# A change to a kernel

A Trainium2 kernel in Tile. Each change is traced through the code before it is run; then its result is given, and at the end why.

## The inputs

From the reference program:

~~~python
D_MODEL = 1024
BATCH = 1
SEQ = 1024
DEPTH = 1
DEC_BATCH = 1
DEC_SEQ = 32
PAST_LEN = 512
CHUNK = 64
N_META = 16
Q_BLOCK = 128
SB_HEADS = 8
SB_HEAD_DIM = 64
SB_WIDTH = SB_HEADS * SB_HEAD_DIM
HG_HEADS = 4
HG_HEAD_DIM = 128
HG_WIDTH = HG_HEADS * HG_HEAD_DIM
D_FF = 2816
EPS = 1e-6
IN_SPLITS = [SB_WIDTH, SB_WIDTH, SB_WIDTH, HG_WIDTH, HG_WIDTH, HG_WIDTH, HG_WIDTH, D_MODEL, D_MODEL]
N_IN = sum(IN_SPLITS)
kernel_name = 'streaming_stickbreak_hgrn2_macaron'
_drawn_inputs = setup_inputs
def setup_inputs(seed: int = 0) -> dict:
    key = jax.random.key(seed)
    ks = jax.random.split(key, 32)
    nrm = lambda k, s, sc: jax.random.normal(k, s, jnp.float32) * sc
    gain = lambda k, s: 1.0 + 0.02 * jax.random.normal(k, s, jnp.float32)
    L_cache = N_META + PAST_LEN
    return {
        'x_prompt': nrm(ks[0], (BATCH, SEQ, D_MODEL), 1.0),
        'x_sample': nrm(ks[1], (DEC_BATCH, DEC_SEQ, D_MODEL), 1.0),
        'cache_sb_k': nrm(ks[2], (DEPTH, DEC_BATCH, L_cache, SB_HEADS, SB_HEAD_DIM), 1.0),
        'cache_sb_v': nrm(ks[3], (DEPTH, DEC_BATCH, L_cache, SB_HEADS, SB_HEAD_DIM), 1.0),
        'state_hgrn': nrm(ks[4], (DEPTH, DEC_BATCH, HG_HEADS, HG_HEAD_DIM, HG_HEAD_DIM), 0.5),
        'meta_tokens': nrm(ks[5], (N_META, D_MODEL), 1.0),
        'ffn1_norm': gain(ks[6], (DEPTH, D_MODEL)),
        'ffn1_w_gate': nrm(ks[7], (DEPTH, D_MODEL, D_FF), D_MODEL ** -0.5),
        'ffn1_w_up': nrm(ks[8], (DEPTH, D_MODEL, D_FF), D_MODEL ** -0.5),
        'ffn1_w_down': nrm(ks[9], (DEPTH, D_FF, D_MODEL), D_FF ** -0.5),
        'mix_norm': gain(ks[10], (DEPTH, D_MODEL)),
        'w_in': nrm(ks[11], (DEPTH, D_MODEL, N_IN), D_MODEL ** -0.5),
        'b_gate': nrm(ks[12], (DEPTH, 2 * D_MODEL), 0.02),
        'hg_lb_logits': nrm(ks[13], (DEPTH + 1, HG_WIDTH), 0.1),
        'hg_out_norm': gain(ks[14], (DEPTH, HG_WIDTH)),
        'w_branch_a': nrm(ks[15], (DEPTH, SB_WIDTH, D_MODEL), SB_WIDTH ** -0.5),
        'w_branch_b': nrm(ks[16], (DEPTH, HG_WIDTH, D_MODEL), HG_WIDTH ** -0.5),
        'w_out': nrm(ks[17], (DEPTH, D_MODEL, D_MODEL), D_MODEL ** -0.5),
        'ffn2_norm': gain(ks[18], (DEPTH, D_MODEL)),
        'ffn2_w_gate': nrm(ks[19], (DEPTH, D_MODEL, D_FF), D_MODEL ** -0.5),
        'ffn2_w_up': nrm(ks[20], (DEPTH, D_MODEL, D_FF), D_MODEL ** -0.5),
        'ffn2_w_down': nrm(ks[21], (DEPTH, D_FF, D_MODEL), D_FF ** -0.5),
        'final_norm': gain(ks[22], (D_MODEL,)),
    }
def setup_inputs(seed=0):
    import zlib
    import numpy as np
    out = dict(_drawn_inputs(seed))
    spreads = {}
    factors = {'ffn1_norm': 5.47,
     'b_gate': 22.554,
     'hg_out_norm': 64.0,
     'ffn2_norm': 8.0,
     'final_norm': 7.965,
     'cache_sb_k': 8.0,
     'cache_sb_v': 6.738}
    for name, (base, spread) in spreads.items():
        noise = np.random.default_rng([zlib.crc32(name.encode()), seed]).standard_normal(out[name].shape)
        drawn = base * np.exp(spread * noise) if base else spread * noise
        out[name] = __import__('jax').numpy.asarray(drawn.astype(out[name].dtype))
    for name, factor in factors.items():
        out[name] = (out[name] * factor).astype(out[name].dtype)
    return out
~~~

## The kernel

This version passes the check below. Parts that the changes do not touch are left out, as marked.

~~~python
from contextlib import ExitStack
import numpy as np
import concourse.bass as bass
import concourse.tile as tile
from concourse import mybir
from concourse._compat import with_exitstack
F32 = mybir.dt.float32
F32R = mybir.dt.float32r
BF16 = mybir.dt.bfloat16
AF = mybir.ActivationFunctionType
ALU = mybir.AluOpType
AX = mybir.AxisListType
P = 128
D = 1024
KC = D // P
N_META = 16
SEQ = 1024
NS = 32
T = N_META + SEQ + NS
SAMP0 = N_META + SEQ
TT = ((0, 400), (400, 384), (784, 288))
TD = ((16, 384), (400, 384), (784, 288))
TW = 400
# ... lines 24 to 28 left out
D_FF = 2816
FC = D_FF // P
# ... lines 31 to 39 left out
GW = 384
LEVELS = (64, 32, 16, 8, 4, 2, 1)
NF = len(LEVELS) - 1
def _constants():
    ident = np.eye(P, dtype=np.float32)
    ones = np.ones((P, P), np.float32)
# ... lines 46 to 50 left out
    for L in LEVELS[2:]:
        same = (s[:, None] // (2 * L)) == (s[None, :] // (2 * L))
        left = (s[:, None] // L) % 2 == 0
        right = (s[None, :] // L) % 2 == 1
        masks.append((same & left & right).astype(np.float32))
    masks.append(np.eye(BL, dtype=np.float32))
    masks = np.tile(np.stack(masks, 1).reshape(BL, NF * BL), (4, 1))
    return np.ascontiguousarray(
        np.concatenate([ident, ones, causal, sample, masks], 1))
C_ID, C_ON, C_CA, C_SM, C_HG, C_END = 0, 128, 256, 384, 416, 416 + NF * BL
BANKS = {"mm": 2, "z": 4, "tr": 1, "o": 1}
def rev(ap):
    last = ap.ap[-1]
    return bass.AP(ap.tensor, ap.offset + (last[1] - 1) * last[0],
                   [list(x) for x in ap.ap[:-1]] + [[-last[0], last[1]]])
@with_exitstack
def tile_encoder_step(ctx, tc, x_prompt, x_sample, cache_k, cache_v, state_hgrn, meta_tokens,
# ... lines 68 to 72 left out
    V, A, G = nc.vector, nc.scalar, nc.gpsimd
    class InOrder:
        on, last = False, None
        def queue(self, made):
            if self.on:
                if self.last is not None:
                    tc.add_manual_dep(made.ins, self.last.name, order, reason="order")
                self.last = made.ins
            return made
        def matmul(self, *args, **more):
            return self.queue(nc.tensor.matmul(*args, **more))
        def transpose(self, *args, **more):
            return self.queue(nc.tensor.transpose(*args, **more))
    PE = InOrder()
# ... lines 87 to 93 left out
    def act(out, in_, func, **more):
        i = A.activation(out, in_, func, **more).ins
        tc.add_manual_dep(i, table["set"].name, order, reason="table")
        table["used"].append(i)
    base = ctx.enter_context(tc.tile_pool(name="base", bufs=1))
    wp = ctx.enter_context(tc.tile_pool(name="wp", bufs=3))
    banks = {}
    def psum(kind):
        if "pool" in banks:
            banks.pop("pool").__exit__(None, None, None)
        if kind is not None:
# ... lines 105 to 113 left out
        return banks["of"].tile([P, 512], F32, tag=tag, name=f"ps_{tag}", bufs=BANKS[tag])
    def two_banks(tag):
        return banks["of"].tile([P, 2, 512], F32, tag=tag, name=tag, bufs=2 if tag == "pu" else 1)
# ... lines 117 to 123 left out
    ones = cst[:, C_ON:C_ON + P]
    gains = base.tile([P, 3, KC], F32, name="gains")
# ... lines 126 to 133 left out
    class Wide:
        def __init__(self, tag, dt):
            self.tiles = [base.tile([P, KC, max(n, SLOTS[j] * QW // 2)], dt, tag=f"{tag}{j}", name=f"{tag}{j}")
                          for j, (_, n) in enumerate(TT)]
        def __getitem__(self, key):
            p, k, s = key
            for tile_, (t0, n) in zip(self.tiles, TT):
# ... lines 141 to 144 left out
    def weights(parts, own=None):
        raw = wp.tile([P, D], F32, tag="raw", name="raw", bufs=2)
# ... lines 147 to 156 left out
        if own is None:
            hi = wp.tile([P, D], F32R, tag="whi", name="whi")
# ... lines 159 to 162 left out
        V.tensor_tensor(lo, raw, hi.bitcast(F32), op=ALU.subtract)
        return hi, lo
    mark = [None]
    def products(ps, n, terms):
        last = len(terms) - 1
        for j, (wh, wl, xh, xl) in enumerate(terms):
            PE.matmul(ps[:, :n], wh, xh, start=(j == 0), stop=False)
            PE.matmul(ps[:, :n], wh, xl, start=False, stop=False)
            mark[0] = PE.matmul(ps[:, :n], wl, xh, start=False, stop=(j == last)).ins
    def ktile(w, k):
        return w[:, k * P:(k + 1) * P]
    def split(dst_h, dst_l, src):
        A.activation(dst_h, src, AF.Copy)
        V.tensor_tensor(dst_l, src, dst_h.bitcast(F32), op=ALU.subtract)
    width = [TW]
    homes = {"junk": ("ms", 1), "diag": ("ys", 1)}
# ... lines 179 to 206 stand in the diff
            waiting.pop(0)()
    def scale_rows(pool, ps, R, t0, n, eng=G):
        s = slice(t0, t0 + n)
        ms = pool.tile([P, width[0]], F32, tag="ms", name="ms", bufs=1)[:, :n]
        y = pool.tile([P, width[0]], F32, tag="ys", name="ys", bufs=1)[:, :n]
        A.activation(ms, ps[:, :n], AF.Identity, scale=1.0 / D, bias=epsb)
        act(y, ms, AF.Ln)
        act(y, y, AF.Exp, scale=-0.5)
        eng.tensor_tensor(ms, ms, y, op=ALU.mult)
        eng.tensor_tensor(ms, ms, y, op=ALU.mult)
        eng.tensor_scalar(ms, ms, -0.5, 1.5, op0=ALU.mult, op1=ALU.add)
        eng.tensor_tensor(R[:, s], y, ms, op=ALU.mult)
    def chunks(acc, t0, n):
        return [acc[:, k, t0:t0 + n] for k in range(KC)]
# ... lines 221 to 224 left out
    x1_dram = dram.tile([P, KC, T], F32, name="x1_dram")
    gate_dram = dram.tile([16, P, T], F32, name="gate_dram")
    x0_dram = dram.tile([P, KC, T], F32, name="x0_dram")
    x2_dram = dram.tile([P, KC, T], F32, name="x2_dram")
    mid_dram = [dram.tile([FC // 2, P, 2, 7, 2, qw], F32, name=f"mid{j}_dram") for j, qw in enumerate((QW, QW2))]
# ... lines 230 to 240 left out
    def slots(tag, j, dt, n=None, qw=QW):
        n = SLOTS[j] if n is None else n
        return base.tile([P, n, 4, qw], dt, tag=f"{tag}{j}", name=f"{tag}{j}s")
    def product(ps, w, x, first):
        wh, wl = w
        xh, xl = x
        n = xh.shape[-1]
        for k in range(4):
            for j, (a, b) in enumerate(((wh, xh), (wh, xl), (wl, xh))):
                mark[0] = PE.matmul(ps[:, :n], ktile(a, k), b[:, k, :], start=(first and k == 0 and j == 0),
                                    stop=(k == 3 and j == 2), skip_group_check=True).ins
    class Seven:
        def __init__(self, pool, t0, qw, w_gate, w_up, mids, tags, homes):
            self.pool, self.t0, self.qw, self.w_gate, self.w_up, self.tags = pool, t0, qw, w_gate, w_up, tags
# ... lines 255 to 261 stand in the diff
        def where(self, g, th, b):
            c = self.t0 + (2 * b + th) * self.qw
            return g[:, c:c + self.qw]
        def send(self, i, gs):
            def part(c, th):
                return gs[c][:, self.t0:].rearrange("p (b t n) -> p b t n", b=2, t=2)[:, :, th]
            def away(name, v, left=None, right=None):
                def work():
                    if left is not None:
                        V.tensor_tensor(v, left, right, op=ALU.subtract)
                    at = self.stages.pop(0) if i == FC // 2 - 1 else ("R", "st")[len(self.later) % 2]
                    shape = [P, 2, 2, self.qw]
                    if at == "R":
# ... lines 275 to 280 stand in the diff
                    nc.gpsimd.dma_start(self.mids[i, :, :, NAMES.index(name)], st.bitcast(F32))
                self.later.append(work)
            b11, b12, b21, b22 = (part(c, th) for c in range(2) for th in range(2))
            away("B11", b11)
            away("T1", b11, b12, b11)
            away("B21", b21)
            away("T3", b12, b22, b12)
# ... lines 288 to 296 stand in the diff
        def plain(self, c, before=lambda q: None, after=lambda q: None):
            qw, where = self.qw, self.where
            gw = self.ahead.pop(c) if c in self.ahead else self.block(self.w_gate, c)
            uw = self.block(self.w_up, c)
            g = self.tile("g", [P, T])
            for q in range(4):
                before(q)
                b, th = divmod(q, 2)
                pss = []
                for wh, wl in (gw, uw):
                    ps = bank(rotate=True)
                    for kh in range(2):
                        ks = slice(kh * 512, (kh + 1) * 512)
                        product(ps, (wh[:, ks], wl[:, ks]), self.B[kh, th, b], kh == 0)
                    pss.append(ps)
                after(q)
                silu(where(g, th, b), pss[0][:, :qw])
                V.tensor_tensor(where(g, th, b), pss[1][:, :qw], where(g, th, b), op=ALU.mult)
            self.gs.append(g)
# ... lines 316 to 320 left out
            h = wp.tile([P, D], F32R, tag="whi", name="whi")
# ... lines 322 to 324 left out
        def unit(self, w, i, gs, gate):
            qw, where, hilo, X = self.qw, self.where, self.hilo, self.X
            raws = []
            for x in range(2):
                raw = self.tile("raw2", [P, D]) if x else wp.tile([P, D], F32, tag="raw", name="raw", bufs=2)
                c = 2 * i + x
                nc.sync.dma_start(raw.rearrange("p (k m) -> p k m", k=KC),
                                  w[0][:, c * P:(c + 1) * P].rearrange("(k p) m -> p k m", p=P))
                raws.append(raw)
# ... lines 334 to 337 left out
            V.tensor_tensor(s1, a21, a22, op=ALU.add)
# ... lines 339 to 345 left out
            def out(c, th, b, part, ps):
                to = where(gs[c], th, b)
                if gate:
                    if part is not None:
                        V.tensor_tensor(to, part, ps[:, :qw], op=ALU.add)
                    silu(to, ps[:, :qw] if part is None else to)
                else:
                    if part is not None:
                        V.tensor_tensor(part, part, ps[:, :qw], op=ALU.add)
                    V.tensor_tensor(to, ps[:, :qw] if part is None else part, to, op=ALU.mult)
            parts = [self.tile("s", [P, 4, qw]) for b in range(2)]
            x, y, z = {}, {}, {}
            def first(b):
                x[b] = bank(rotate=True)
                product(x[b], A11, X["B11", b], True)
                A.activation(parts[b][:, 0], x[b][:, :qw], AF.Copy)
# ... lines 362 to 365 left out
            def third(b):
                product(x[b], S2, X["T2", b], False)
                A.activation(parts[b][:, 1], x[b][:, :qw], AF.Copy)
            def fourth(b):
                y[b] = bank(rotate=True)
                product(y[b], S1, X["T1", b], True)
                A.activation(parts[b][:, 2], y[b][:, :qw], AF.Copy)
# ... lines 373 to 377 left out
                out(0, 1, b, parts[b][:, 1], y[b])
            def seventh(b):
                product(x[b], A22, X["T4", b], False)
                out(1, 0, b, None, x[b])
            steps = first, second, third, fourth, fifth, sixth, seventh
            if i == FC // 2 - 1 and not gate:
                for b in range(2):
                    for step in steps:
                        step(b)
            else:
# ... lines 388 to 394 stand in the diff
                self.unit(self.w_gate, i, gs, True)
                self.unit(self.w_up, i, gs, False)
                while self.later:
                    self.later.pop(0)()
                self.send(i, gs)
        class Home:
            def __init__(self, ff, i):
                self.ff, self.i, self.at = ff, i, {}
            def load(self, b):
                ff, j = self.ff, self.i % 3
                tag, n = ((("xh0", 6), ("xh1", 6)), (("xl0", 6), ("xl1", 6)), (("xh2", 4), ("xl2", 4)))[j][b]
                t = base.tile([P, n, 2, ff.qw], F32R, tag=tag, name=f"u_{tag}")
                nc.sync.dma_start(t.bitcast(F32), ff.mids[self.i, :, b, 0:n])
                for x in range(n):
                    self.at[NAMES[x], b] = t[:, x]
            def load_rest(self):
                ff, j = self.ff, self.i % 3
                x = 6 if j < 2 else 4
                for tag, bufs in ff.homes[j]:
                    t = ff.pool.tile([P, 2, 2, ff.qw], F32R, tag=tag, name=f"u_{tag}", bufs=bufs)
                    nc.sync.dma_start(t.bitcast(F32), ff.mids[self.i, :, :, x])
                    for b in range(2):
                        self.at[NAMES[x], b] = t[:, b]
# ... lines 418 to 424 left out
        def lanes(self, w, which, own=None):
            raw = wp.tile([P, D], F32, tag="raw", name="raw", bufs=2)
# ... lines 427 to 443 left out
            V.tensor_tensor(s[:, 2], a21, a22, op=ALU.add)
# ... lines 445 to 450 left out
                sh = wp.tile([P, 4, 2, P], F32R, tag="whi", name="whi")
# ... lines 452 to 456 left out
        def down(self, w, resid, final, after, early):
            qw, last = self.qw, FC // 2 - 1
            accs = [slots("acc", j, F32, None, qw) for j in range(3)]
            self.acc = acc = [accs[m // 3][:, m % 3] for m in range(KC)]
            begun = set()
            class Job:
                def __init__(job, units, mp, b=None):
                    job.units, job.mp, job.b, job.done = units, mp, b, None
                def tile(job, tag):
                    return two_banks(tag) if job.b is None else bank("o" if tag == "pf" else "z")
                def at(job, ps):
                    return ps[:, :, :qw] if job.b is None else ps[:, :qw]
                def product(job, ps, a, x, first):
                    for b in range(2) if job.b is None else (job.b,):
                        to = ps[:, b, :qw] if job.b is None else ps[:, :qw]
                        for u, (unit, W, lane) in enumerate(job.units):
                            (wh, wl), v = W[a], unit.at[x, b]
                            for j, (p, q) in enumerate(((wh, 0), (wh, 1), (wl, 0))):
                                mark[0] = PE.matmul(to, p[:, lane], v[:, q], start=(first and u == 0 and j == 0),
                                                    stop=(u == len(job.units) - 1 and j == 2),
                                                    skip_group_check=True).ins
                def out(job, mh, th, ps):
                    m = 2 * job.mp + mh
                    if job.b is None:
# ... lines 481 to 483 left out
                    if (m, th, job.b) in begun or (m, th, None) in begun or (m, th, 0) in begun and job.b is None:
                        V.scalar_tensor_tensor(to, job.at(ps), 0.5, to, op0=ALU.mult, op1=ALU.add)
                    else:
                        begun.add((m, th, job.b))
                        A.activation(to, job.at(ps), AF.Copy, scale=0.5)
                def p1(job):
# ... lines 490 to 492 left out
                    A.activation(job.at(job.u), job.at(job.v), AF.Copy)
# ... lines 494 to 501 left out
                    job.product(job.u, "S2", "T2", False)
                    job.out(1, 0, job.u)
                def p5(job):
                    job.product(job.f, "A22", "T4", False)
                    job.out(1, 0, job.f)
                def p6(job):
                    job.product(job.u, "S1", "T1", False)
                    job.out(1, 1, job.u)
                def p7(job):
# ... lines 511 to 521 stand in the diff
                    step(job.p1)
                    if before:
                        step(before.p6)
                    step(job.p2)
                    step(job.p4 if job.done == "end" else job.p3)
                    if before:
# ... lines 528 to 533 stand in the diff
                    step(job.p5)
                    before = job
                if before.done != "end":
                    before.p6()
                before.p7()
                while queue:
                    queue.pop(0)()
            units = {}
            def add_residual(m):
                r = self.tile("s", [P, 4, qw])
                nc.sync.dma_start(r.rearrange("p q n -> p (q n)"), resid[:, m, self.t0:])
                V.tensor_tensor(acc[m], acc[m], r, op=ALU.add)
            def sends(n):
                for _ in range(n):
                    self.later.pop(0)()
# ... lines 549 to 554 stand in the diff
            sends(4)
# ... lines 556 to 562 stand in the diff
                for s in range(1, last + 1):
                    for mp in ((0, 1) if s % 2 else (2, 3)):
                        if s == last - 1 and mp == 1 or s == last and mp == 3:
                            continue
                        if mp % 2 == 0 and s < last:
                            units[s + 1] = self.home(s + 1)
                        W = ahead if s == 1 and mp == 0 else self.lanes(w, ((s - 1, mp), (s, mp)))
# ... lines 570 to 576 stand in the diff
            W3 = self.lanes(w, ((last - 1, 3), (last, 3)))
            W1 = self.lanes(w, ((last - 2, 1), (last - 1, 1)))
            W01 = self.lanes(w, ((last, 0), (last, 1)), ("raw2", "s"))
            functions(final)
            if early:
                early()
            jobs = []
            for b in range(2):
                u8, u9, u10 = (units[last - 2 + x] for x in range(3))
                jobs += [Job([(u9, W3, 0), (u10, W3, 1)], 3, b), Job([(u10, W01, 0)], 0, b),
                         Job([(u8, W1, 0), (u9, W1, 1), (u10, W01, 1)], 1, b)]
            jobs[2].done, jobs[5].done = lambda: after(0), "end"
            run(jobs)
            for work in after(1):
                work()
            PE.on, PE.last = False, None
    with tc.tile_pool(name="f1", bufs=2) as pool:
        ff = Seven(pool, 0, QW, ffn1_w_gate, ffn1_w_up, mid_dram[0],
                   dict(g=("g", 4), s=("s", 2), S=("S", 2), raw2=("raw2", 2)),
                   ((("xe2", 1),), (("xe3", 1),), (("xe0", 1), ("xe1", 1), ("st", 1))))
        B, X = ff.B, ff.X
        def f32s(tag, bufs=2):
# ... lines 599 to 609 left out
        G.memset(odds, 0.0)
        rows = []
        for q in range(4):
            for h in range(2):
# ... lines 614 to 616 left out
                rows.append(xt)
# ... lines 618 to 622 left out
        R = base.tile([P, T], F32, tag="R", name="R")
        functions("silu_and_others")
        def scales(tiles):
# ... lines 626 to 628 left out
            for j, xt in enumerate(tiles):
                for h in range(2):
                    junk = temp(pool, "junk")
                    A.activation(junk.bitcast(BF16)[:, :512], xt[:, h * 512:(h + 1) * 512], AF.Square,
                                 accum_out=ss[:, h, j:j + 1])
            ms, y, r1 = ss[:, 0, :m], ss[:, 1, :m], ss[:, 2, :m]
            V.tensor_tensor(ms, ms, y, op=ALU.add)
            V.tensor_scalar(ms, ms, 1.0 / D, EPS, op0=ALU.mult, op1=ALU.add)
            G.tensor_tensor(y, ms, half[:, :m], op=ALU.pow)
            V.tensor_tensor(r1, y, y, op=ALU.mult)
            V.tensor_tensor(ms, ms, r1, op=ALU.mult)
            V.tensor_scalar(ms, ms, -0.5, 1.5, op0=ALU.mult, op1=ALU.add)
            V.tensor_tensor(r1, y, ms, op=ALU.mult)
            return [r1[:, j:j + 1] for j in range(m)]
        def spread(q, r1, odd):
            diag = temp(pool, "diag")
            ps = bank(rotate=True)
            for h in range(2):
                c = slice(h * P, (h + 1) * P)
                G.tensor_scalar(diag[:, c], ident, r1[h], None, op0=ALU.mult)
                PE.matmul(ps[:, c], ones, diag[:, c], start=True, stop=True)
            p, c = slice(32 * q, 32 * q + ODD), slice(2 * P, QW)
            G.tensor_scalar(diag[p, c], ident[p, p], odd[p], None, op0=ALU.mult)
            PE.matmul(ps[:, c], ones[p], diag[p, c], start=True, stop=True)
            A.activation(R[:, q * QW:(q + 1) * QW], ps[:, :QW], AF.Copy)
        hi, lo = ([slots(tag, j, F32R) for j in range(3)] for tag in ("xh", "xl"))
# ... lines 655 to 658 left out
        last = [extra(j, F32) for j in range(2)]
        def value(kh, th, b):
            return last[b] if (kh, th) == (1, 0) else plain[b][:, {(0, 0): 0, (0, 1): 1, (1, 1): 2}[kh, th]]
        def columns(q):
            b, th = divmod(q, 2)
            for kh in range(2):
                x0 = f32s("s")
                v = value(kh, th, b)
                for k in range(4):
# ... lines 668 to 674 left out
                    V.scalar_tensor_tensor(v[:, k], ps[:, :QW], gains[:, 0, 4 * kh + k:4 * kh + k + 1],
                                           R[:, q * QW:(q + 1) * QW], op0=ALU.mult, op1=ALU.mult)
# ... lines 677 to 703 left out
        def columns_ahead(q):
            if q == 0:
                r = scales(rows[0:2] + [odds])
                found.append(r[2])
# ... lines 708 to 717 left out
        for b in range(2):
            X["T4", b] = B[0, 1, b]
            split(*X["T4", b], t4s[b])
            X["B11", b], X["B21", b], X["B22", b] = B[0, 0, b], B[1, 0, b], B[1, 1, b]
        ff.rest()
        fed = {}
        homes.update(sq=("S", 2))
        def early1():
            fed["w"] = weights([(w_in[0][:, COL_ZF:COL_ZF + P], KC)])
        def after1(b):
# ... lines 728 to 740 stand in the diff
        xh, xl, R = xh1, xl1, R1
        def project(col, evac, tiles=TT):
            project_all([(col, evac)], tiles)
        def project_all(units, tiles=TT, rotate=False, between=None, ahead=()):
            ws = list(ahead) + [weights([(w_in[0][:, col:col + P], KC)]) for col, _ in units[len(ahead):]]
            pending = []
            for t0, n in tiles:
                for (wh, wl), (_, evac) in zip(ws, units):
                    ps = bank("mm", rotate=rotate)
                    products(ps, n, [(ktile(wh, k), ktile(wl, k), xh[:, k, t0:t0 + n], xl[:, k, t0:t0 + n])
# ... lines 751 to 761 stand in the diff
        def zf_unit(h):
            def evac(ps, t0, n):
                z = oab[:, h, t0:t0 + n]
                V.tensor_tensor(z, ps[:, :n], R[:, t0:t0 + n], op=ALU.mult)
                raw_gates.append(z)
                if not waiting:
                    if table["name"] != "sigmoid_and_others":
                        functions("sigmoid_and_others")
                    while raw_gates:
                        z = raw_gates.pop(0)
# ... lines 772 to 778 stand in the diff
        project_all([gate_spec(pool, j) for j in js], TD)
    def gate_unit(pool, j):
        gate_units(pool, [j])
    def gate_spec(pool, j):
        def evac(ps, t0, n):
            st = pool.tile([P, GW], F32, tag="gst", name="gst", bufs=2)
            V.tensor_tensor(st[:, :n], ps[:, :n], R[:, t0:t0 + n], op=ALU.mult)
            nc.sync.dma_start(gate_dram[j, :, t0:t0 + n], st[:, :n])
        return COL_GA + j * P, evac
    units = list(range(16))
    fill = (1, 0, 1, 1, 0, 1, 1, 0, 1, 1, 1, 0)
    with tc.tile_pool(name="hg", bufs=1) as pool:
        def g_unit(h):
            def evac(ps, t0, n):
                st = pool.tile([P, GW], F32, tag="gst", name="gst", bufs=2)
                sg = oab[:, 4 + h, t0:t0 + n]
                V.tensor_tensor(sg, ps[:, :n], R[:, t0:t0 + n], op=ALU.mult)
                act(st[:, :n], sg, AF.Sigmoid)
                V.scalar_tensor_tensor(sg, sg, hgn[:, h:h + 1], st[:, :n], op0=ALU.mult, op1=ALU.mult)
            return COL_G + h * P, evac
        project_all([zf_unit(3)], TT, True)
        for h in range(HG):
            project_all([g_unit(h)], TD, True)
# ... lines 802 to 808 left out
        V.tensor_tensor(lsum, lg[:, 0, :], lg[:, 1, :], op=ALU.add)
# ... lines 810 to 813 left out
        V.tensor_tensor(lb, lg[:, 0, :], lg[:, 1, :], op=ALU.add)
        V.tensor_tensor(lb, lb, lg[:, 0, :], op=ALU.subtract)
        omlb = base.tile([P, HG], F32, name="omlb")
        V.tensor_scalar(omlb, lb, -1.0, 1.0, op0=ALU.mult, op1=ALU.add)
        scs = [pool.tile([P, P], F32, name=f"sc{j}") for j in range(2)]
        for t in scs:
            G.memset(t, 0.0)
        heads = {}
        def head_units(h):
            qs, ivs, ims = heads.setdefault(h, ([], [], []))
            def evac_q(ps, t0, n):
                q = pool.tile([P, GW], F32, tag="q", name="q", bufs=4)
                V.tensor_tensor(q[:, :n], ps[:, :n], R[:, t0:t0 + n], op=ALU.mult)
                qs.append(q)
            project(COL_QH + h * P, evac_q, TD)
            def evac_i(ps, t0, n):
                ih = pool.tile([P, TW], F32, tag="ih", name="ih", bufs=2)
                V.tensor_tensor(ih[:, :n], ps[:, :n], R[:, t0:t0 + n], op=ALU.mult)
                def rows():
# ... lines 833 to 841 left out
                    ivs.append(iv)
                    if n != GW:
                        im = pool.tile([NS, P], F32, tag="im", name="im", bufs=3)
                        A.activation(im[:w], pt[:w, 3 * P:], AF.Copy)
                        ims.append(im)
                return rows
            project(COL_IH + h * P, evac_i)
        def decays(f, kg, q, r0, wr, wf):
# ... lines 850 to 859 left out
            ms = [m]
            prod, x = f[:, r0:r0 + wr], 0
            by_block = {}
            for L in (1, 2, 4, 8, 16, 32):
# ... lines 864 to 884 left out
                ms.append(m)
# ... lines 886 to 898 left out
            last = None
# ... lines 900 to 903 left out
            if wr > wf:
# ... lines 905 to 910 left out
                last = by_block[32][:, wf // 32:wf // 32 + 1]
            return ms[::-1], qe, kd, (total, last)
        behind_meta = pool.tile([P, N_META + 1], F32, name="behind_meta")
        G.memset(behind_meta[:, N_META:], 1.0)
        head_units(0)
        for h in range(HG):
            qs, ivs, ims = heads.pop(h)
            S = None
            for g, (t0, n) in enumerate(TT):
# ... lines 920 to 926 left out
                V.tensor_scalar(f[:, :n], oab[:, h, t0:t0 + n], omlb[:, h:h + 1], lb[:, h:h + 1],
                                op0=ALU.mult, op1=ALU.add)
                kg = pool.tile([P, TW], F32, tag="kg", name="kg", bufs=2)
                V.tensor_scalar(kg[:, :n], f[:, :n], -1.0, 1.0, op0=ALU.mult, op1=ALU.add)
                wf = npr * P
                ms, qe, kd, total = decays(f, kg, q, r0, wr, wf)
# ... lines 933 to 943 left out
                def scores(pp, c, blocks):
                    for l in range(NF):
                        for i in range(blocks):
                            x = c + i * BL
                            fine = l < NF - 1
                            left = ms[l + 2][:, x:x + BL] if fine else kg[:, r0 + x:r0 + x + BL]
                            right = ms[l + 2][:, x:x + BL] if fine else q[:, x:x + BL]
# ... lines 951 to 956 left out
                    V.tensor_reduce(sd[:rows], pm[:rows].rearrange("p (l t) -> p t l", l=NF), axis=AX.X, op=ALU.add)
                    return sd
                def chunk(j):
                    c = j * P
                    pp = bank("z")
                    PE.matmul(pp[0:64, 0:64], ms[0][:, c:c + 64], ms[0][:, c + 64:c + P], start=True, stop=True)
                    for x in (0, 64):
                        PE.matmul(pp[x:x + BL, 64:96], ms[1][:, c + x:c + x + BL], ms[1][:, c + x + BL:c + x + 64],
                                  start=True, stop=True)
                    sd = scores(pp, c, 4)
                    sc = scs.pop(0)
                    scs.append(sc)
# ... lines 969 to 971 left out
                    for i in range(4):
                        rows = slice(i * BL, (i + 1) * BL)
                        (G if i < 2 else V).tensor_copy(sc[rows, rows], sd[rows])
# ... lines 975 to 988 left out
                for j in range(npr):
                    c = j * P
                    if j >= 1 and j + 1 < npr:
                        ready.append(chunk(j + 1))
                    sc = ready.pop(0)
# ... lines 994 to 996 left out
                    V.scalar_tensor_tensor(new, S, total[0][:, j:j + 1], pU[:, c:c + P],
                                           op0=ALU.mult, op1=ALU.add)
                    S = new
                if g == 2:
# ... lines 1001 to 1008 left out
                    V.scalar_tensor_tensor(new, Sin, total[1], pU[:, 3 * P:], op0=ALU.mult, op1=ALU.add)
                    nc.sync.dma_start(o_shg[0, 0, h], new)
                    nc.sync.dma_start(o_phg[0, 0, h], S)
                if fill[3 * h + g] == 2:
                    gate_unit(pool, units.pop(0))
                sq = pool.tile([P, GW], F32, tag="gst", name="sq", bufs=2)
                A.activation(sq[:, :wr], po[:, :wr], AF.Square)
                pn = bank("z")
                PE.matmul(pn[:, :wr], ones, sq[:, :wr], start=True, stop=True)
                xs = pool.tile([P, GW], F32, tag="xs", name="xs")
                y = pool.tile([P, GW], F32, tag="y", name="y")
                V.tensor_scalar(xs[:, :wr], pn[:, :wr], 1.0 / P, EPS, op0=ALU.mult, op1=ALU.add)
# ... lines 1021 to 1034 left out
    with tc.tile_pool(name="at", bufs=1) as pool:
        ends = pool.tile([P, 2 * NS], F32, name="ends")
        G.memset(ends, 0.0)
        def keep(f, p, name):
            t = (pool.tile([P, NS], F32, tag="keep", name="keep", bufs=4) if name == "k"
                 else oab[:, p, SAMP0:SAMP0 + NS])
            A.activation(t, f[:, SAMP0:SAMP0 + NS], AF.Copy)
            return t
        def fine(p):
            out = []
            for name in "qk":
                out.append([pool.tile([P, SEQ], F32R, tag=name + x, name=name + x) for x in "hl"])
# ... lines 1047 to 1051 left out
        def weigh(parts, n, carry):
            rows = parts[-1][0].stop
            left = pool.tile([P, 513], F32, tag="left", name="left", bufs=4)
            at = pool.tile([P, 512], F32, tag="aa", name="aa", bufs=4)
            st = left[:, 512 - n:512]
# ... lines 1057 to 1068 left out
        def flip(at, rows, cols, tag="tr"):
# ... lines 1070 to 1158 left out
        class Cached:
# ... lines 1160 to 1164 left out
                kc = pool.tile([P, 5, P], F32, tag="raw", name="kc", bufs=3)
# ... lines 1166 to 1188 left out
            def flips(self):
                p, both = self.p, self.both
                qs, ks, vs = (samp[p][x] for x in "qkv")
                if p % 2 == 0:
                    both["zs"] = pool.tile([P, 560], F32, tag="kt", name="zs")
# ... lines 1194 to 1239 left out
        def projected(p, name):
            f = pool.tile([P, T], F32, tag="raw", name="raw", bufs=3)
# ... lines 1242 to 1245 left out
            def done():
# ... lines 1247 to 1321 left out
        both = [{"vc": [], "vs": []} for _ in range(2)]
        pieces += [Cached(p, both[p // 2]) for p in range(4)] + [Sample(2 * x, both[x]) for x in range(2)]
        late = []
        first = stream(pair_units(0))
# ... lines 1326 to 1330 left out
        PE.on = True
        while late:
            late.pop(0)()
        stages = [[x for x in pieces if getattr(x, "p", 0) == p and isinstance(x, (Whole, Ends))] for p in range(4)]
        stages.append(pieces[-6:])
        share = {}
        for count, stage in zip(todo, stages):
# ... lines 1338 to 1357 left out
        PE.on = False
    oh, ol = big("xh", F32R), big("xl", F32R)
    for t0, n in TD:
        for k in range(KC):
            split(oh[:, k, t0:t0 + n], ol[:, k, t0:t0 + n], oab[:, k, t0:t0 + n])
    width[0] = GW
    with tc.tile_pool(name="f2", bufs=2) as pool:
        acc = big("acc", F32)
        for t0, n in TD:
            nc.sync.dma_start(acc[:, :, t0:t0 + n], x1_dram[:, :, t0:t0 + n])
        def merge(m):
            wh, wl = weights([(w_branch_a[0][:, m * P:(m + 1) * P], 4), (w_branch_b[0][:, m * P:(m + 1) * P], 4)])
# ... lines 1370 to 1386 left out
        R2 = base.tile([P, T], F32, tag="R", name="R")
# ... lines 1388 to 1390 left out
        B, X = ff.B, ff.X
        homes.update(tot=("ga", 2), sq=("gb", 2), junk=("ms", 1))
        def squares(t0, n):
            tots = []
            for first, last, eng in ((0, 4, G), (4, KC, V)):
                tot = temp(pool, "tot")
                A.activation(tot[:, :n], acc[:, first, t0:t0 + n], AF.Square)
                for k in range(first + 1, last):
                    sq = temp(pool, "sq")
# ... lines 1400 to 1402 left out
            def finish():
# ... lines 1404 to 1408 left out
            waiting.append(finish)
# ... lines 1410 to 1429 left out
        def sums(b):
            def f32s(tag):
                return ff.tile(tag, [P, 4, QW2])
            def less(out, kh, th, other, oh=None):
                cuts = sorted({x for q in (2 * b, 2 * b + 1) for c, _, w in pieces(q) for x in (c, c + w)})
                def at(kh, th, c, w):
# ... lines 1436 to 1471 left out
        def out_block(cs, mids, last):
            ws = [weights([(w_out[0][c * P:(c + 1) * P, :], 1)], ff.spare if x == 2 else None) for x, c in enumerate(cs)]
# ... lines 1474 to 1502 left out
        PE.on = True
        out_block((5, 6, 7), [mids.pop(m) for m in range(5, KC)], True)
        ff.plain(0, after=lambda q: finish_one())
        PE.on, PE.last = False, None
# ... lines 1507 to 1514 left out
        def after2(half):
            if not found:
                found.append(base.tile([P, D], F32, tag="R", name="gfin"))
# ... lines 1518 to 1554 left out
def kernel(**inputs):
# ... lines 1556 to 1559 left out
    for name in _INS + ["const"]:
        a = _constants() if name == "const" else np.ascontiguousarray(inputs[name])
        arrays[f"in_{name}_dram"] = a
        args.append(nc.dram_tensor(f"in_{name}_dram", a.shape, mybir.dt.from_np(a.dtype), kind="ExternalInput").ap())
    for i, shape in enumerate(_OUTS):
        args.append(nc.dram_tensor(f"out_{i}_dram", shape, F32, kind="ExternalOutput").ap())
# ... lines 1566 to 1569 left out
~~~

## The check

Each version is built for the chip and then run in the instruction-level simulator with its race detector on. The run must end, and the outputs must be finite and agree with the reference within bounds. A version can fail by a data race, a semaphore race, a deadlock, NaN or inf, wrong values, a read of memory that it has not written, or a refusal by the build. The simulator fills memory that was never written with NaN and refuses most reads of bytes that still belong to an earlier tile. Tile gives a tile its slot at its first write; tiles of one tag take their slots in the order in which the code first writes them, while other ready work may be reordered; a deadlock over slots is found when the kernel is built. The race detector takes semaphore waits and drains, with what follows from them, as order. Queue order serves between TensorE's matmuls and transposes, except in the row-tile case below; on another engine it does not order a compute instruction's write after an earlier compute instruction's read, whatever the distance. It also counts as data races, when nothing orders them, two engines on one PSUM bank and 32-partition quadrant, reads included; two matmuls from different row tiles of one tiling mode into one bank and quadrant; and two Pool instructions in which different Q7 cores both read or both write the same 16 partitions, the cores being counted from each operand's start partition. A wait on an engine's compute instruction covers its earlier compute instructions. Most reads of SBUF or PSUM bytes last written under another tensor's name are refused, padding included.

## Change 1, to the kernel above

~~~diff
--- before.py
+++ after.py
@@ -179,28 +179,36 @@
     def temp(pool, tag, bufs=2):
         tag, bufs = homes.get(tag, (tag, bufs))
         return pool.tile([P, width[0]], F32, tag=tag, name=f"t_{tag}", bufs=bufs)
-    def normalise(pool, srcs, xh, xl, j, R, t0, n):
+    def normalise(pool, srcs, xh, xl, j, R, t0, n, together=True):
         s = slice(t0, t0 + n)
-        for k in range(KC):
+        tots = {}
+        def gain(k):
             g = gains[:, j, k:k + 1]
             A.activation(xh[:, k, s], srcs[k], AF.Copy, scale=g)
             V.scalar_tensor_tensor(xl[:, k, s], srcs[k], g, xh[:, k, s].bitcast(F32),
                                    op0=ALU.mult, op1=ALU.subtract)
-        tots = []
-        for first, last, eng in ((0, 5, G), (5, KC, V)):
-            tot = temp(pool, "ys" if tots else "ms", 1)
-            A.activation(tot[:, :n], srcs[first], AF.Square)
-            for k in range(first + 1, last):
+        def square(k):
+            first = k < 5
+            if first not in tots:
+                tots[first] = R[:, s] if first else pool.tile([P, width[0]], F32, tag="g", name="tot", bufs=4)[:, :n]
+                A.activation(tots[first], srcs[k], AF.Square)
+            else:
                 sq = temp(pool, "sq")
                 A.activation(sq[:, :n], srcs[k], AF.Square)
-                eng.tensor_tensor(tot[:, :n], tot[:, :n], sq[:, :n], op=ALU.add)
-            tots.append(tot)
+                (G if first else V).tensor_tensor(tots[first], tots[first], sq[:, :n], op=ALU.add)
+            if len(tots) == 2 and k == 7:
+                waiting.append(finish)
         def finish():
             ps = bank(rotate=True)
-            PE.matmul(ps[:, :n], ones, tots[0][:, :n], start=True, stop=False)
-            PE.matmul(ps[:, :n], ones, tots[1][:, :n], start=False, stop=True)
+            PE.matmul(ps[:, :n], ones, tots[True], start=True, stop=False)
+            PE.matmul(ps[:, :n], ones, tots[False], start=False, stop=True)
             scale_rows(pool, ps, R, t0, n)
-        waiting.append(finish)
+        def both(k):
+            gain(k)
+            square(k)
+        if together:
+            return [lambda k=k: both(k) for k in (0, 5, 1, 2, 6, 3, 4, 7)]
+        return [lambda k=k: gain(k) for k in range(KC)] + [lambda k=k: square(k) for k in (0, 5, 1, 2, 6, 3, 4, 7)]
     waiting = []
     def finish_one():
         while waiting:
@@ -255,7 +263,7 @@
             self.mids, self.homes = mids, homes
             self.B, self.X, self.ahead = {}, {}, {}
             self.gs, self.later, self.groups = [], [], 0
-            self.stages = ["R", "st", "s", "s", "R", "st", "s"]
+            self.stages = ["R", "e", "e", "st", "s", "s", "R"]
         def tile(self, name, shape, dt=F32):
             tag, bufs = self.tags[name]
             return self.pool.tile(shape, dt, tag=tag, name=name, bufs=bufs)
@@ -275,6 +283,8 @@
                         st = base.tile(shape, F32R, tag="R", name="st")
                     elif at == "st":
                         st = self.pool.tile(shape, F32R, tag="st", name="st", bufs=1)
+                    elif at == "e":
+                        st = self.early.pop(0)
                     else:
                         st = self.tile(at, shape, F32R)
                     split(st[:, :, 0], st[:, :, 1], v)
@@ -288,9 +298,9 @@
             away("B22", b22)
             away("T2", b22, b22, b11)
             away("T4", b21, b21, b22)
-        def tick(self):
+        def tick(self, every=2):
             self.groups += 1
-            if self.later and self.groups % 2:
+            if self.later and self.groups % every == 0:
                 self.later.pop(0)()
         def block(self, w, c):
             return weights([(w[0][:, c * P:(c + 1) * P], KC)])
@@ -388,7 +398,7 @@
                 for step in steps:
                     for b in range(2):
                         step(b)
-                    self.tick()
+                    self.tick(1 if i == FC // 2 - 1 else 2)
         def rest(self):
             for i in range(1, FC // 2):
                 gs = [self.tile("g", [P, T]) for _ in range(2)]
@@ -511,11 +521,11 @@
                     job.product(job.u, "S4", "B22", False)
                     job.out(0, 1, job.u)
             def run(jobs):
-                queue, count = [], [0]
+                queue, count, every = [], [0], [1]
                 def step(product):
                     product()
                     count[0] += 1
-                    if queue and count[0] % 5 == 0:
+                    if queue and count[0] % every[0] == 0:
                         queue.pop(0)()
                 before = None
                 for job in jobs:
@@ -528,6 +538,7 @@
                         step(before.p7)
                         if before.done:
                             queue += before.done()
+                            every[0] = max(1, 20 // len(queue))
                     step(job.p3 if job.done == "end" else job.p4)
                     if job.done == "end":
                         step(job.p6)
@@ -549,6 +560,8 @@
             PE.on = True
             W = self.lanes(w, ((0, 2), (0, 3)))
             units.update({i: self.Home(self, i) for i in range(2)})
+            self.early = [self.pool.tile([P, 2, 2, qw], F32R, tag=tag, name="st", bufs=bufs)
+                          for tag, bufs in self.homes[2][:2]]
             for i in range(2):
                 units[i].load_rest()
                 units[i].load(0)
@@ -556,7 +569,9 @@
             for i in range(2):
                 units[i].load(1)
             ahead = self.lanes(w, ((0, 0), (1, 0)), ("raw2", None))
-            run([Job([(units[0], W, l)], 2 + l, b) for b in range(2) for l in range(2)])
+            jobs = [Job([(units[0], W, l)], 2 + l, b) for b in range(2) for l in range(2)]
+            jobs[-1].done = "end"
+            run(jobs)
             sends(3)
             adds = {2: (0,), 3: (4,), 4: (1, 2), 5: (5, 6), 6: (3,), 7: (7,)}
             def steps():
@@ -570,7 +585,10 @@
                         if mp % 2:
                             for m in adds.get(s, ()):
                                 add_residual(m)
-                        yield Job([(units[s - 1], W, 0), (units[s], W, 1)], mp)
+                        job = Job([(units[s - 1], W, 0), (units[s], W, 1)], mp)
+                        if s == last and mp == 2:
+                            job.done = "end"
+                        yield job
             psum("pairs")
             run(steps())
             psum("singles")
@@ -728,13 +746,16 @@
             if "R" not in fed:
                 fed.update(xh=big("xh", F32R), xl=big("xl", F32R), R=base.tile([P, T], F32, tag="R", name="R"))
             flat = [a.rearrange("p q n -> p (q n)") for a in ff.acc]
-            for t0, n in TT[1:] if b else TT[:1]:
+            works = []
+            def keep(t0, n):
                 for m in range(KC):
                     nc.sync.dma_start(x1_dram[:, m, t0:t0 + n], flat[m][:, t0:t0 + n])
-                normalise(pool, [a[:, t0:t0 + n] for a in flat], fed["xh"], fed["xl"], 1, fed["R"], t0, n)
-            return []
+            for t0, n in TT[1:] if b else TT[:1]:
+                keep(t0, n)
+                works += normalise(pool, [a[:, t0:t0 + n] for a in flat], fed["xh"], fed["xl"], 1, fed["R"], t0, n,
+                                   not b)
+            return works
         ff.down(ffn1_w_down, x0_dram, "natural_log_exp_and_others", after1, early1)
-        waiting.pop(0)()
         xh1, xl1, R1 = fed["xh"], fed["xl"], fed["R"]
         homes.clear()
         oab = big("acc", F32)
@@ -751,11 +772,11 @@
                                      for k in range(KC)])
                     if pending:
                         pending.pop()()
+                    if between and wh is ws[0][0]:
+                        between()
                     later = evac(ps, t0, n)
                     if later:
                         pending.append(later)
-                    if between:
-                        between()
             if pending:
                 pending.pop()()
         raw_gates = []
@@ -772,7 +793,7 @@
                         act(z, z, AF.Sigmoid)
             return COL_ZF + h * P, evac
         PE.on = True
-        project_all([zf_unit(h) for h in range(3)], TT, True, lambda: waiting and waiting.pop(0)(),
+        project_all([zf_unit(h) for h in range(3)], TT, True, lambda: waiting.pop(0)(),
                     [fed["w"]])
         PE.on, PE.last = False, None
     def gate_units(pool, js):
~~~

### Trace

1. The diff, hunk by hunk.
 - `normalise` now returns closures. The first total becomes `R[:, s]`, the second a `tag="g"` tile with 4 bufs; they replace `ms` and `ys`.
 - `self.stages` becomes `["R", "e", "e", "st", "s", "s", "R"]`, and stage `"e"` takes `self.early.pop(0)`.
 - `tick` takes `every`, which is 1 in the last unit and otherwise 2.
 - `run` uses `every[0]` in place of 5, set to `max(1, 20 // len(queue))`.
 - `self.early` is two tiles on the tags of `homes[2][:2]`.
 - The last jobs of the first two `run` calls get `done = "end"`.
 - `after1` returns work; the `waiting.pop(0)()` after `down` goes.
 - `between` moves before `evac` and runs for the first unit only.

2. Does every square land in a total before `finish` is queued? The order is (0, 5, 1, 2, 6, 3, 4, 7).
 - k=0 makes `tots[True]` by an activation into `R[:, s]`; k=5 makes `tots[False]`.
 - 1, 2, 3 and 4 add on GpSimd, 6 and 7 on VectorE.
 - At k=7, `len(tots)` is 2 and `finish` is appended, after all eight. The lambdas bind `k=k`.
 - `finish` is a local of each `normalise` call, so each closure set has its own `tots`.

3. Is `R[:, s]` safe as total and result?
 - The matmul reads it as an F32 SBUF moving operand of at most 400 columns. `scale_rows` then ends with `eng.tensor_tensor(R[:, s], y, ms, ...)`. Here `ms` comes from `ps`, which comes from that matmul, so the write follows the read by data.
 - Readers of the finished scale are in `evac`, written after `finish`; the dependence is tracked per tile access.
 - The three spans 0–400, 400–784 and 784–1072 are disjoint.
 - All operands start at partition 0 and span 128 partitions, so each Pool core keeps its own 16.

4. Can the slots of `R` and `g` be obtained at the earlier first write?
 - The first write of `fed["R"]` is now in the queue during the b=1 jobs. The tile before it on tag `R` is the last stage, T4, sent in `sends(3)` before the long run. It is released by its outgoing DMA.
 - Unit 10's activation tiles on tag `g` are last read by the seven sends. Three totals go into four buffers.
 - The total is 400 wide and the tag has tiles of `[P, T]`, so the slot does not grow.

5. Are xh0 and xl0 free when queued gains write them? The last units are 8, 9 and 10.
 - 9 % 3 = 0 puts b=0 in `xh0`, b=1 in `xh1`. 10 % 3 = 1 gives `xl0`/`xl1`, and 8 % 3 = 2 gives `xh2`/`xl2`.
 - After job 2's `p7`, no later job reads b=0 data. Queued work covers `TT[0]`, which writes `xh0`/`xl0`.
 - `TT[1:]` waits for `after(1)`, after `run`. The remaining b=1 products never wait on those writes.

6. The pacing.
 - `after1(0)` returns 8 closures, so every[0] = 20 // 8 = 2.
 - After job 2's `p7` come two steps of job 3, seven of job 4 and eight of job 5. What is left goes in the final `while queue`.
 - No queued closure here issues TensorE work, so they add nothing to the PE order chain.
 - Could `len(queue)` be 0? `after1` gives 8. The second `down` takes `after2`, whose return lies in left-out lines. The old `after1` returned `[]`, so the old queue machinery served only `after2`. That makes an empty list unlikely, though not visible.

7. Is `"end"` legal on the other two runs?
 - `before.done()` is called only on a job that has a successor, so the marked job must be last. First run: `jobs[-1]`. Second: last = 10, s = 10 gives mp 2 and 3, and 3 is skipped, so (10, 2) is last.
 - An end job runs p1, p2, p4, p3, p6, p5, p7, against p1, p2, p3, p4, p5, p6, p7.
 - p4 adds S2·T2 to `u`, p6 adds S1·T1 to `u`, and the last product adds S4·B22. Their order on `u` is kept. p5 adds to `f` after p3. The body of p3 is left out; the final run already used this order for the same methods.
 - In pairs mode `pu` has two buffers, so `before.u` and `job.u` coexist until `before.p7`. `pf` is one tile, and the earlier job's p5 is issued before this job starts.
 - The tail skips p6 for an end job and issues p7 once, so no product is doubled or lost.

8. The stages. Unit 10 queues seven sends, which `sends(4)` and `sends(3)` consume: B11 R, T1 e, B21 e, T3 st, then B22 s, T2 s, T4 R. Seven stages, two of them `e`, two early tiles.
 - Could a tick pop a unit-10 send before `self.early` exists? `send(10)` comes after both its units, and `tick` is called there only in `unit`. The last unit's gate pass ticks seven times and drains unit 9's seven items, which use `R`/`st`.
 - The shape `[P, 2, 2, qw]` F32R equals that of `load_rest` on the same tags, so no tag grows.
 - In the first feed-forward the tags are `xe0` and `xe1`. Units 0 and 1 load `xe2` and `xe3`; unit 2's `load_rest` comes later and waits for the outgoing DMA. Old tiles there have their readers in finished unit products. `split` fills both halves before the DMA reads.
 - The second feed-forward's homes are left out; three entries per third home are implied by names 4 to 6.

9. `project_all`. Three tiles call `between` once each, and `waiting` holds exactly three `finish` closures (0, 1, 2 in `TT` order), so no pop meets an empty list.
 - At tile 0, products of h=0, then `finish` for `TT[0]`, then `evac` reading `R[:, 0:400]`: the scale is written first.
 - Does the h=0 bank, held over `finish`, block the chain? `finish` takes another rotating bank. The rotation code is left out, but nothing printed needs a later TensorE instruction.
 - At tile 2, `waiting` empties before h=0's `evac`, so the sigmoid table load follows the last Ln and Exp.
 - `ms` and `ys` are now `scale_rows`'s alone, so they simply rotate.

10. Weighing. The riskiest new access is `R[:, s]` used as a running total before the scale. It closes on the data chain matmul → `ps` → `ms` → `R`. The early stage tiles close on their release by DMA before unit 2 loads. The unseen rotation, the second homes and `after2` leave some doubt. No printed line leads to a failure, so a pass is forecast.

Verdict before the run: it passes the check (chance of passing: 83 in 100).

### Result

The version passed the check.

## Why change 1 passed

A near version deadlocked:

~~~text
DeadlockException: Deadlock detected!
Tile whi_8874 (needed by I-8876, InstActivation from kernel.py::162) is waiting for a slot of tag 'whi' (without tag= or offset=, a tile's tag is its name) of pool 'wp' (bufs=3); all of that tag's slots are held by whi_8112, whi_8578, whi_8584.
Tile raw_9052 (needed by I-9053, InstDMACopy from kernel.py::152) is waiting for a slot of tag 'raw' (without tag= or offset=, a tile's tag is its name) of pool 'wp' (bufs=2); all of that tag's slots are held by raw_8872, raw_8959.
[cut]
~~~

From that version to this one:

~~~diff
--- before.py
+++ after.py
@@ -191,16 +191,16 @@
             first = k < 5
             if first not in tots:
-                tots[first] = temp(pool, "ms" if first else "ys", 1)
-                A.activation(tots[first][:, :n], srcs[k], AF.Square)
+                tots[first] = R[:, s] if first else pool.tile([P, width[0]], F32, tag="g", name="tot", bufs=4)[:, :n]
+                A.activation(tots[first], srcs[k], AF.Square)
             else:
                 sq = temp(pool, "sq")
                 A.activation(sq[:, :n], srcs[k], AF.Square)
-                (G if first else V).tensor_tensor(tots[first][:, :n], tots[first][:, :n], sq[:, :n], op=ALU.add)
+                (G if first else V).tensor_tensor(tots[first], tots[first], sq[:, :n], op=ALU.add)
             if len(tots) == 2 and k == 7:
                 waiting.append(finish)
         def finish():
             ps = bank(rotate=True)
-            PE.matmul(ps[:, :n], ones, tots[True][:, :n], start=True, stop=False)
-            PE.matmul(ps[:, :n], ones, tots[False][:, :n], start=False, stop=True)
+            PE.matmul(ps[:, :n], ones, tots[True], start=True, stop=False)
+            PE.matmul(ps[:, :n], ones, tots[False], start=False, stop=True)
             scale_rows(pool, ps, R, t0, n)
         def both(k):
~~~

The place most easily broken is where the totals live between `normalise` and `finish`. In code order, the totals of all three spans are first written before `project_all`. `between` runs once per tile, ahead of the `h=0` `evac`, so the third `finish` comes only at tile 2.

The near version put the totals in `ms` and `ys` with one buffer each. Tiles of one tag are first written in code order, so `scale_rows` of the first `finish` gets `ms` only after the third total, which the third `finish` releases. Every `evac` of tile 0 reads the `R` that this `scale_rows` makes. Ordered TensorE work before the third `finish` takes seven product banks and two `finish` banks, nine in all, and none can be evacuated. PSUM has eight banks (skill page), so the cycle closes.

The message names only `whi` and `raw`, and is cut; likely these are the downstream end. The three held `whi` tiles fit the three zf units' weights, kept by products that cannot finish.

Here `tots[first] = R[:, s]` needs no rotating slot, and `tag="g"` with `bufs=4` holds three totals. `scale_rows` then gets `ms` and `ys` without waiting for a later `finish`. Its write to `R[:, s]` follows the matmul's read through `ps` and `ms`.

On a chip. No chip run of this version is shown, and a pass in the simulator leaves that open.

The trace in hindsight. Steps 3, 4 and 9 decided it: the data chain through `ps`, three totals in four `g` buffers, and `ms`/`ys` left to `scale_rows`. The trace never counted what one-buffer totals would do with three delayed `finish` calls: nine banks wanted before the third.

Step 9 is false in "`ms` and `ys` are now `scale_rows`'s alone": `homes` also sends `junk` to `ms` and `diag` to `ys` in the same pool. Those uses come earlier, so the outcome stands.

Steps 6, 8 and 9 rested on left-out lines: the return of `after2`, the second homes, and the bank rotation. The pass settles that none of these fails in this check.

To carry over. When a change delays the reader of a tile, count the tiles of that tag first written before the reader runs, and count the PSUM banks that ordered TensorE work holds until then.
